# A change to a kernel

A Trainium2 kernel in raw Bass. Each change is traced through the code before it is run; then its result is given, and at the end why.

## The inputs

From the reference program:

~~~python
D_MODEL = 1024
BATCH = 1
SEQ = 256
DEPTH = 1
RET_HEADS = 8
RET_DK = 64
RET_DV = 128
RET_CHUNK = 128
DIFF_HEADS = 8
DIFF_DK = 64
DIFF_DV = 2 * DIFF_DK
Q_BLOCK = 128
EPS = 1e-6
RET_QK = RET_HEADS * RET_DK
RET_V = RET_HEADS * RET_DV
DIFF_QK = DIFF_HEADS * 2 * DIFF_DK
DIFF_V = DIFF_HEADS * DIFF_DV
IN_SPLITS = (RET_QK, RET_QK, RET_V, RET_V, DIFF_QK, DIFF_QK, DIFF_V, DIFF_V, D_MODEL, D_MODEL)
N_IN = 2 * RET_QK + 2 * RET_V + 2 * DIFF_QK + 2 * DIFF_V + 2 * D_MODEL
DEPTH_2 = 2
N_A = DEPTH_2 // 2
N_B = DEPTH_2 - N_A
N_HEADS = 16
HEAD_DIM = D_MODEL // N_HEADS
D_FF = 2816
CONV_WIDTH = 31
RMS_EPS = 1e-6
LN_EPS = 1e-5
HALF_STEP = 0.5
_drawn_inputs = setup_inputs
def setup_inputs(seed=0):
    out = dict(first_inputs(seed))
    for name, value in second_inputs(seed + 1).items():
        if name != "x":
            out[name + "_2"] = value
    return out
def setup_inputs(seed=0):
    import zlib
    import numpy as np
    out = dict(_drawn_inputs(seed))
    spreads = {}
    factors = {'ret_norm_g': 8.0,
     'diff_q_norm_g': 8.0,
     'diff_k_norm_g': 8.0,
     'diff_lq1': 200.0,
     'diff_lk1': 46.352,
     'diff_lq2': 8.0,
     'diff_lk2': 8.0,
     'diff_sub_norm_g': 8.0,
     'ffn1_norm_2': 5.305,
     'mix_norm_2': 4.666,
     'ffn2_norm_2': 6.256,
     'conv_b_pw1_2': 32.222,
     'conv_b_dw_2': 22.959,
     'conv_ln_g_2': 19.764,
     'conv_ln_b_2': 39.9,
     'conv_b_pw2_2': 28.198,
     'kv_norm_2': 18.5,
     'final_norm_2': 25.778}
    for name, (base, spread) in spreads.items():
        noise = np.random.default_rng([zlib.crc32(name.encode()), seed]).standard_normal(out[name].shape)
        drawn = base * np.exp(spread * noise) if base else spread * noise
        out[name] = __import__('jax').numpy.asarray(drawn.astype(out[name].dtype))
    for name, factor in factors.items():
        out[name] = (out[name] * factor).astype(out[name].dtype)
    return out
~~~

## The kernel

This version passes the check below. Parts that the changes do not touch are left out, as marked.

~~~python
import math
from contextlib import ExitStack
import concourse.bass as bass
from concourse import mybir
F32 = mybir.dt.float32
F32R = mybir.dt.float32r
ACT = mybir.ActivationFunctionType
ALU = mybir.AluOpType
AX = mybir.AxisListType
P = 128
T = 256
TT = T // P
D = 1024
KT = D // P
CW = 512
SLOTS = 4
AHEAD = 2
SLAB_K = 4
F = 2816
FW = CW // 2
FC = F // FW
FT = F // P
DOWN_SLABS = 2 * FT // SLAB_K
FFN_SLABS = 2 * FC + DOWN_SLABS
EPS, LN_EPS = 1e-6, 1e-5
# ... lines 26 to 29 left out
SP = 3
# ... lines 31 to 36 left out
QR, KR, VR, QD, KD, VD, GR, MR, GD, MD, WR, WD, WO = 0, 1, 2, 4, 6, 8, 10, 12, 14, 16, 18, 20, 22
W_IN_COLS = ([0, 512, 1024, 1536] + [3072, 3584, 4096, 4608, 5120, 5632] + [2048, 2560]
             + [7168, 7680] + [6144, 6656] + [8192, 8704])
# ... lines 40 to 53 left out
PLACE, SLABS = places()
# ... lines 55 to 66 left out
GROW = {n: i * KT for i, n in enumerate(GAINS)}
GROW |= {n: len(GAINS) * KT + i * CGS for i, n in enumerate(GROUP_GAINS)}
NG = len(GAINS) * KT + len(GROUP_GAINS) * CGS
RS_X, RS_F1A, RS_MIXA, RS_F2A, RS_KV, RS_MIXB, RS_F2B, RS_OUT = range(8)
# ... lines 71 to 77 left out
def build(nc, A, out):
    with ExitStack() as ctx:
        def sb(name, shape, dt=F32, to=ctx):
            return to.enter_context(nc.sbuf_tensor(name, shape, dt))
        def sem(name):
            return ctx.enter_context(nc.semaphore(name))
        raw = sb("raw", [P, SLOTS, SLAB_K * CW])
        whi = sb("whi", [P, SLOTS, SLAB_K * CW], F32R)
        wlo = sb("wlo", [P, SLOTS, SLAB_K * CW], F32R)
        h = sb("h", [P, TT, D])
        aT = sb("aT", [P, KT, 2, T], F32R)
        aT_hi, aT_lo = aT[:, :, 0, :], aT[:, :, 1, :]
        ident = sb("ident", [P, P])
        gain = sb("gain", [P, NG])
        mhalf = sb("mhalf", [P, 32])
        stats = sb("stats", [P, TT, 2, 6])
        rs = sb("rs", [P, 8, TT])
        rs_tmp = sb("rs_tmp", [P, 8, TT])
# ... lines 96 to 105 stand in the diff
        qkT_d = sb("qkT_d", [P, 2 * DH, T], to=first)
        qk_r = sb("qk_r", [P, TT, D], to=first)
        v_r = sb("v_r", [P, TT, D], to=first)
# ... lines 109 to 138 left out
        act_out = sb("act_out", [P, 2, FW // P, T], to=second)
# ... lines 140 to 143 left out
        hT_hi = sb("hT_hi", [P, FT, T], F32R, to=second)
        hT_lo = sb("hT_lo", [P, FT, T], F32R, to=second)
        kT = sb("kT", [P, KT, T], to=second)
        vS = sb("vS", [P, TT, D], to=second)
        g_out = sb("g_out", [P, D], to=second)
# ... lines 149 to 183 left out
        acc_pair = [ctx.enter_context(nc.psum_tensor(f"acc{p}", [P, TT, CW], F32)) for p in range(2)]
        acc = [[pair[:, t, :] for t in range(TT)] for pair in acc_pair]
        tp_pair = ctx.enter_context(nc.psum_tensor("tp", [P, 2, CW], F32))
        tp = [tp_pair[:, i, :] for i in range(2)]
        att_pair = ctx.enter_context(nc.psum_tensor("att", [P, 2, CW], F32))
        att = [att_pair[:, i, :] for i in range(2)]
        spair = [att_pair, acc_pair[1], tp_pair]
        landed = [sem(f"slab_landed{i}") for i in range(SLOTS)]
        hi_ready = sem("hi_ready")
        lo_ready = sem("lo_ready")
        half_done = sem("half_done")
        acc_free = sem("acc_free")
# ... lines 196 to 200 left out
        tp_ready = sem("tp_ready")
        tp_hi = sem("tp_hi")
        tp_lo = sem("tp_lo")
# ... lines 204 to 210 stand in the diff
        pool_ready = sem("pool_ready")
        gain_t = sem("gain_transposed")
        gain_ready = sem("gain_ready")
        stat_ready = sem("stat_ready")
# ... lines 215 to 217 left out
        rs_ready = sem("rs_ready")
# ... lines 219 to 237 left out
        cent = sem("centred"); sq_ready = sem("squared"); folded = sem("groups_folded")
        delta_ready = sem("mean_ready"); eps_ready = sem("variance_ready"); std_ready = sem("deviation_ready"); var_ready = sem("square_mean_ready")
        normed = sem("normed"); siluc = sem("conv_silu"); silo = sem("conv_split")
        s_score = sem("stick_scored"); s_min = sem("stick_clamped"); s_ln = sem("stick_ln")
# ... lines 242 to 248 stand in the diff
        def ffn_pair(name, c, up):
            g = PLACE[name].g
            ring = [acc_pair[(g + 1) % 2], att_pair, acc_pair[g % 2]]
# ... lines 252 to 265 left out
        SPREADS = ["ffn1a", "ffn2a", "kv", "q", "ffn2b"]
        CENTRED = [(0, 4), (4, PIVOT), (PIVOT, BY_ACT)]
        FFN_AT = {name: i for i, (name, _) in enumerate(FFNS)}
# ... lines 269 to 283 stand in the diff
                for s, (col, half) in enumerate(order):
                    cols = slice(col, col + CW)
                    load(k0 + s, rows(w, 4 * half, 2, cols), rows(w, 4 * half + 2, 2, cols))
            def gated_pair(k, wg, wu, col, half):
                load(k, rows(wg, 4 * half, 4, col), rows(wu, 4 * half, 4, col), halves=1)
            def ffn(name, wg, wu, wd):
# ... lines 290 to 292 left out
                for s in range(DOWN_SLABS):
                    parts = []
                    for q in (2 * s, 2 * s + 1):
                        n, pair = divmod(q, FT // 2)
                        parts.append(rows(wd, 2 * pair, 2, slice(n * CW, (n + 1) * CW)))
# ... lines 298 to 305 stand in the diff
            square(2 * WO, A["w_out"][0], [(c * CW, half) for c, half in order2])
            def ffn_named(name, which, layer):
                ffn(name, A[f"{which}_w_gate_2"][layer], A[f"{which}_w_up_2"][layer], A[f"{which}_w_down_2"][layer])
            ffn_named("ffn1a", "ffn1", 0)
            pw1 = A["conv_w_pw1_2"][0]
# ... lines 311 to 313 left out
            square(p2a.k, A["conv_w_pw2_2"][0], [(c * CW, half) for c, half in pair_order(2)])
            ffn_named("ffn2a", "ffn2", 0)
            square(pkv.k, A["w_kv_2"], [(c * CW, half) for c, half in KV_ORDER])
            ffn_named("ffn1b", "ffn1", 1)
            square(pq.k, A["attn_w_q_2"][0], [(c * CW, half) for c, half in pair_order(2)])
# ... lines 319 to 328 stand in the diff
            steps = [0]
            def own(ins):
                steps[0] += 1
# ... lines 332 to 341 left out
            def rsqrt(dst, src, tmp, scale, eps, done):
                own(nc.gpsimd.tensor_scalar(tmp, src, scale, eps, ALU.mult, ALU.add))
                e = mhalf[:, 0:math.prod(dst.shape[1:])]
                if len(dst.shape) == 3:
                    e = e.rearrange("p (a b) -> p a b", b=dst.shape[2])
                nc.gpsimd.tensor_tensor(dst, tmp, e, ALU.pow).then_inc(done, 1)
            def residual_rs(use):
                pool.wait_ge(stat_ready, use + 1)
                rsqrt(rs[:, use, :], rs_tmp[:, use, :], rs_tmp[:, use, :], 1.0, EPS, rs_ready)
                pool.wait_ge(rs_ready, use + 1)
# ... lines 352 to 429 left out
            for t in range(TT):
                for t2 in range(TT):
                    nc.gpsimd.affine_select(out=pick[:, t, t2, :], in_=pick[:, t, t2, :], compare_op=ALU.not_equal,
                                            fill=1.0, base=P * t2 - t, pattern=[[-2, P]],
# ... lines 434 to 444 left out
            pool.wait_ge(half_done, 2 * pq.k)
# ... lines 446 to 456 left out
                pool.wait_ge(s_sp, i + 1)
                for e in range(2):
                    causal(sp[:, i % SP, e, :], sp[:, i % SP, e, :], 0.0).then_inc(s_spm, 1)
# ... lines 460 to 469 stand in the diff
            def natural(Tx, kt, t):
                return Tx[:, kt, t * P:(t + 1) * P]
            def phase(Tx, kt, t):
                return Tx[:, kt, t:T:2]
            def part(banks, Th, Tl, slot, pos, kts, t, first_, last_, tokens=natural, split=None):
                for j, kt in enumerate(kts):
                    if split and t == 0:
                        pe.wait_ge(*split(kt))
                    cols = slice((pos + j) * CW, (pos + j + 1) * CW)
                    hi_, lo_ = whi[:, slot, cols], wlo[:, slot, cols]
                    mm_(banks[t][:, :], tokens(Th, kt, t), hi_, start=first_ and j == 0, stop=False)
                    mm_(banks[t][:, :], tokens(Tl, kt, t), hi_, start=False, stop=False)
                    last = mm_(banks[t][:, :], tokens(Th, kt, t), lo_, start=False,
                               stop=last_ and j == len(kts) - 1)
                return last
            def slab(k, g, half, Th, Tl, tokens=natural, split=None):
                if half == 0 and g >= 2:
                    pe.wait_ge(acc_free, 2 * (g - 1))
                pe.wait_ge(lo_ready, k + 1)
                for t in range(TT):
                    part(acc[g % 2], Th, Tl, k % SLOTS, 0, range(4 * half, 4 * half + 4), t,
                         half == 0, half == 1, tokens, split).then_inc(half_done, 1)
            def turned_slab(k, g, half, tiles=range(CW // P)):
                if half == 0:
                    pe.wait_ge(acc_free, 2 * (g - 1))
                pe.wait_ge(lo_ready, k + 1)
                slot = k % SLOTS
                for f in tiles:
                    bank, n = divmod(f, FW // P)
                    dst = acc[g % 2][bank][:, n * T:(n + 1) * T]
                    for j in range(SLAB_K):
                        kt = 4 * half + j
                        cols = slice(j * CW + f * P, j * CW + (f + 1) * P)
                        mm_(dst, whi[:, slot, cols], aT_hi[:, kt, :], start=half == 0 and j == 0 and n == 0,
                            stop=False, skip_group_check=True)
                        mm_(dst, whi[:, slot, cols], aT_lo[:, kt, :], start=False, stop=False,
                            skip_group_check=True)
# ... lines 507 to 510 left out
            def wide_slab(k, name, c, half):
                w = PLACE[name]
                pe.wait_ge(lo_ready, k + 1)
                slot = k % SLOTS
                for up in range(2):
                    if half == 0 and c >= 2:
                        pe.wait_ge(acc_free, 2 * (w.g + c - 1) + (up - 1) + 1)
                    for n in range(FW // P):
                        bank = ffn_pair(name, c, up)[:, n, :]
                        f = up * (FW // P) + n
                        for j in range(SLAB_K):
                            kt = 4 * half + j
                            cols = slice(j * CW + f * P, j * CW + (f + 1) * P)
# ... lines 524 to 528 left out
                    last.then_inc(half_done, 1)
# ... lines 530 to 537 left out
            def fill(b, src, kts):
                if b >= 2:
                    pe.wait_ge(tp_lo, b - 1)
                for q, kt in enumerate(kts):
                    for t in range(TT):
                        last = nc.tensor.transpose(tp[b % 2][:, q * T + t * P:q * T + (t + 1) * P],
                                                   src(kt, t), ident[:, :])
                last.then_inc(tp_ready, 1)
            def of(buf):
                return lambda kt, t: buf[:, t, kt * P:(kt + 1) * P]
            def exit_fills(b, g, half):
# ... lines 549 to 554 stand in the diff
                    pe.wait_ge(rsb_ready, SPREADS.index("kv") + 1)
                for s, (c, half) in enumerate(pair_order(FC)):
                    if s == 1:
                        exit_fills(w.b - 2, w.g - 1, 1)
                    pe.wait_ge(tp_lo, w.b - 2 if s < 2 else w.b)
# ... lines 560 to 568 left out
                ready = FC * FFN_AT[name]
                for s in range(DOWN_SLABS):
                    k = w.k + 2 * FC + s
                    g = w.g + FC + (2 * s) // FC
                    pe.wait_ge(lo_ready, k + 1)
                    n0, q0 = divmod(2 * s, FC)
                    n1, q1 = divmod(2 * s + 1, FC)
                    if n0 == n1:
                        if s == 0:
# ... lines 578 to 583 stand in the diff
                        pe.wait_ge(hid_lo, ready + q0 + 1)
                        for t in range(TT):
                            last = part(acc[g % 2], hT_hi, hT_lo, k % SLOTS, 0, range(2 * q0, 2 * q0 + 2), t,
                                        False, True)
                        last.then_inc(half_done, 1)
                        pe.wait_ge(acc_free, 2 * g)
                        for t in range(TT):
                            last = part(acc[(g + 1) % 2], hT_hi, hT_lo, k % SLOTS, 2, range(0, 2), t, True, False)
                        last.then_inc(half_done, 1)
                    if s == 6 and name != "ffn2b":
                        if name in SPREADS:
                            pe.wait_ge(rsb_ready, SPREADS.index(name) + 1)
                        exit_fills(w.b, w.g + FC, 0)
# ... lines 597 to 605 stand in the diff
                    mm_(att[e][:, 0:T], qkT_r[pr, 4 + m, 0:P], qkT_r[pr, m, :], start=True, stop=True)
                for e, pr in enumerate(parts):
                    mm_(att[e][:, T:3 * P], qkT_r[pr, 4 + m, P:T], qkT_r[pr, m, P:T], start=False, stop=True,
                        skip_group_check=True).then_inc(r_score, 1)
# ... lines 610 to 618 stand in the diff
                    split = lambda kt: (tp_lo, {WR: 4, WD: 8, WO: 12}[c] + kt // 2 + 1)
                slab(s, c, half, Th, Tl, split=split)
                if s == GAIN_STEP:
                    pe.wait_ge(gains_landed, 16 * (len(GAINS) - 1 + 2 * len(GROUP_GAINS)))
                    pe.wait_ge(tp_lo, 4)
                    nc.tensor.transpose(tp[0][:, 0:NG], gain_rows[0:NG, :], ident[0:NG, 0:NG]).then_inc(gain_t, 1)
                if 5 <= s < 9:
                    i = s - 5
                    pe.wait_ge(acc_free, 2 if i < 2 else 4)
# ... lines 628 to 636 left out
                if RET0 < s <= RET0 + RH:
                    i = s - RET0 - 1
                    pe.wait_ge(r_prob, i + 1)
                    if i == 0:
                        pe.wait_ge(acc_free, 8)
# ... lines 642 to 904 left out
        def _(act):
            A_ = nc.scalar.activation
            def cast(k, late=0):
# ... lines 908 to 914 stand in the diff
            def done(k, t):
                act.wait_ge(half_done, 2 * k + t + 1)
            def fill_hi(b, dst, kts, g=None):
                act.wait_ge(tp_ready, b + 1)
                if g is None:
                    A_(dst, tp[b % 2][:, :].rearrange("p (k n) -> p k n", n=T), ACT.Copy).then_inc(tp_hi, 1)
                    return
                for q, kt in enumerate(kts):
                    last = A_(dst[:, kt, :], tp[b % 2][:, q * T:(q + 1) * T], ACT.Copy,
                              scale=gain[:, GROW[g] + kt:GROW[g] + kt + 1])
                last.then_inc(tp_hi, 1)
            def fill_copy(b, dst):
                act.wait_ge(tp_ready, b + 1)
                src = tp[b % 2][:, 0:T]
                if len(dst.shape) == 3:
                    src = src.rearrange("p (g n) -> p g n", n=dst.shape[2])
                A_(dst, src, ACT.Copy).then_inc(tp_hi, 1)
            def exit_hi(b, half, g):
                for q in range(2):
                    kt = 4 * half + 2 * q
                    fill_hi(b + q, aT_hi, (kt, kt + 1), g)
# ... lines 936 to 945 stand in the diff
                        for t in range(TT):
                            done(2 * c + 1, t)
                            if 2 * (c - QD) + t > 0:
# ... lines 949 to 951 left out
                for c in range(GR, GR + 8):
                    if s == 2 * c + 2:
                        for t in range(TT):
                            done(2 * c + 1, t)
                            act.wait_ge(acc_free, 2 * c + t)
# ... lines 957 to 963 left out
                if RET0 <= s < RET0 + RH:
# ... lines 965 to 969 left out
                    A_(headbias[:, i % 2, :], rel[:, :], ACT.Exp, scale=LOG_GAMMA[i]).then_inc(rb_ready, 1)
                if RET0 + 1 < s <= RET0 + RH + 1:
# ... lines 972 to 974 left out
                    for t in range(TT):
                        last = A_(tp[i % 2][:, T + t * P:T + (t + 1) * P], tp[i % 2][:, t * P:(t + 1) * P], ACT.Square,
                                  accum_out=ss_r[:, t, i:i + 1])
                    last.then_inc(r_done, 1)
                if DTR0 < s <= DTR0 + 4:
                    for e in range(2):
                        i = 2 * (s - DTR0 - 1) + e
                        act.wait_ge(dt_fill, i + 1)
                        A_(qkT_d[:, 2 * i:2 * i + 2, :], att[i % 2][:, :].rearrange("p (k n) -> p k n", n=T), ACT.Copy,
                           scale=dqk_s[:, i // 4:i // 4 + 1]).then_inc(dt_done, 1)
                if DIF0 + 1 < s <= DIF0 + DH + 1:
# ... lines 986 to 989 left out
                    A_(attT[:, i % 2, :], tp[0][:, 0:3 * P], ACT.Copy).then_inc(d_trc, 1)
# ... lines 991 to 999 left out
                if s in (2 * WO - 1, 2 * WO + 1):
                    n = (s - 2 * WO + 1) // 2
                    for q in range(2):
                        kt = 4 * n + 2 * q
                        fill_hi(12 + 2 * n + q, bT_hi[:, kt:kt + 2, :], None)
# ... lines 1005 to 1010 stand in the diff
                if DIF0 < s <= DIF0 + DH:
                    i = s - DIF0 - 1
                    act.wait_ge(d_max, i + 1)
                    for j in range(2):
                        for q in range(2):
                            cols = slice(0, P) if q == 0 else slice(P, 3 * P)
                            n = 2 * j + q
                            last = A_(prob[:, j, cols], prob[:, j, cols], ACT.Exp,
                                      bias=nmx[:, i % 2, n:n + 1], accum_out=psums[:, i % 2, n:n + 1])
                    last.then_inc(d_exp, 1)
                if DIF0 + 2 < s <= DIF0 + DH + 2:
# ... lines 1022 to 1024 left out
                    for t in range(TT):
                        last = A_(tp[1][:, T + t * P:T + (t + 1) * P], tp[1][:, t * P:(t + 1) * P], ACT.Square,
                                  accum_out=ss_d[:, t, i:i + 1])
                    last.then_inc(d_done, 1)
            def ffn_act(name, use, gain_in, gain_out):
                w = PLACE[name]
                before = FC * FFN_AT[name]
                def low_products(c):
                    for up in range(2):
                        done(w.k + 2 * c + 1, up)
                        act.wait_ge(acc_free, 2 * (w.g + c))
                        A_(low_part[:, up, :, :], ffn_pair(name, c, up)[:, :, T:CW], ACT.Copy)\
                            .then_inc(low_copied, 1)
                def silu(c):
                    act.wait_ge(gate_ready, before + c + 1)
                    A_(act_out[:, c % 2, :, :], act_out[:, c % 2, :, :], ACT.Silu).then_inc(silu_made, 1)
                def hidden(c):
                    act.wait_ge(hid_ready, before + c + 1)
                    A_(hT_hi[:, 2 * c:2 * c + 2, :], hid[:, c % 2, :, :], ACT.Copy).then_inc(hid_hi, 1)
# ... lines 1044 to 1049 left out
                for s in range(4, 2 * FC):
# ... lines 1051 to 1054 left out
                        silu(s // 2 - 1)
                    cast(w.k + s + AHEAD)
                low_products(FC - 1)
                hidden(FC - 2)
# ... lines 1059 to 1064 stand in the diff
                    cast(w.k + 2 * FC + s + AHEAD)
            ffn_act("ffn1a", RS_F1A, "ffn1a", "mixa")
            def glu_sigmoid(c):
                for t in range(TT):
                    act.wait_ge(acc_free, 2 * (p1.g + c) + t + 1)
                    A_(pre[:, c % 2, t, FW:CW], pre[:, c % 2, t, FW:CW], ACT.Sigmoid).then_inc(glu_sig, 1)
# ... lines 1071 to 1083 left out
            for i in range(BY_ACT):
# ... lines 1085 to 1088 left out
                A_(y[:, i, :], att[i % 2][:, 0:P], ACT.Identity, bias=gain[:, b:b + 1]).then_inc(conv_done, 1)
# ... lines 1090 to 1129 left out
            def stick_out_hi(j):
                act.wait_ge(s_pv, j + 1)
                A_(aT_hi[:, j, :], acc[0][j % 2][:, 0:T], ACT.Copy).then_inc(s_hi, 1)
            for i in range(SH // 2 + 3):
                if i < SH // 2:
                    e = sp_raw[:, i % SP, :, :]
                    act.wait_ge(s_min, i + 1)
                    A_(e, e, ACT.Exp).then_inc(act_step, 1)
                    act.wait_ge(act_step, i + 1)
                    A_(e, e, ACT.Ln, bias=1.0).then_inc(s_ln, 1)
                if 2 <= i < SH // 2 + 2:
                    n = i - 2
                    act.wait_ge(s_arg, n + 1)
                    A_(wexp[:, n % SP, :, :], wexp[:, n % SP, :, :], ACT.Exp).then_inc(s_exp, 1)
# ... lines 1144 to 1147 left out
                if i == SH // 2 + 1:
                    cast(po.k + 2)
            for s in range(1, 4):
                if s == 3:
# ... lines 1152 to 1157 stand in the diff
            steps = [0]
            def step(ins):
                steps[0] += 1
                ins.then_inc(dve_step, 1)
            def sync():
                dve.wait_ge(dve_step, steps[0])
            def low(k):
                if k >= SLABS:
                    return
                slot = k % SLOTS
                dve.wait_ge(hi_ready, k + 1)
                V.tensor_tensor(wlo[:, slot, :], raw[:, slot, :], whi[:, slot, :].bitcast(F32), ALU.subtract)\
                    .then_inc(lo_ready, 1)
            def done(k, t):
                dve.wait_ge(half_done, 2 * k + t + 1)
            def fill_lo(b, hi_, lo_, kts, g=None):
                dve.wait_ge(tp_hi, b + 1)
                if g is None:
                    V.tensor_tensor(lo_, tp[b % 2][:, :].rearrange("p (k n) -> p k n", n=T), hi_.bitcast(F32),
                                    ALU.subtract).then_inc(tp_lo, 1)
                    return
                for q, kt in enumerate(kts):
                    last = V.scalar_tensor_tensor(lo_[:, kt, :], tp[b % 2][:, q * T:(q + 1) * T],
                                                  gain[:, GROW[g] + kt:GROW[g] + kt + 1],
                                                  hi_[:, kt, :].bitcast(F32), ALU.mult, ALU.subtract)
                last.then_inc(tp_lo, 1)
            def fill_copy(b, dst):
                dve.wait_ge(tp_hi, b + 1)
                V.tensor_copy(dst, tp[b % 2][:, T:2 * T]).then_inc(tp_lo, 1)
# ... lines 1187 to 1190 left out
            def stats_half(t, n):
                step(V.bn_stats(stats[:, t, n, :], h[:, t, n * CW:(n + 1) * CW]))
            def stats_close(use):
                sync()
                for t in range(TT):
                    step(V.bn_aggr(mv[:, t, :], stats[:, t, :, :]))
                sync()
# ... lines 1198 to 1212 stand in the diff
                    V.tensor_scalar(dst(t), acc[g % 2][t][:, :], scale[:, t:t + 1], None, ALU.mult)\
                        .then_inc(acc_free, 1)
# ... lines 1215 to 1228 stand in the diff
            for s in range(2 * FIRST_CHUNKS):
                if s == 3:
                    dve.wait_ge(rs_ready, 1)
                for c in (0, 1, 2, 3, 8, 9):
                    if s == (c + 3 if c < 2 else 2 * c + 2):
                        dst = {0: qk_r, 1: qk_r, 2: v_r, 3: v_r, 8: qk_r, 9: qk_r}[c]
# ... lines 1235 to 1242 left out
                for c in range(GR, GR + 8):
                    if s == 2 * c + 2:
                        cols = slice((c % 2) * CW, (c % 2 + 1) * CW)
                        for t in range(TT):
                            dve.wait_ge(act_read, act_base[c] + t + 1)
                            if c in (MR, MR + 1, MD, MD + 1):
                                sig = sig_r if c < GD else sig_d
                                V.tensor_scalar(sig[:, t, cols], tanhs[:, :], 0.5, 0.5, ALU.mult, ALU.add)\
                                    .then_inc(acc_free, 1)
# ... lines 1252 to 1254 left out
                            dst = gated if c < MR else v_r[:, t, cols]
# ... lines 1256 to 1275 left out
                if DIF0 < s <= DIF0 + DH:
# ... lines 1277 to 1281 left out
                    for j in range(2):
                        for q in range(2):
                            cols = slice(0, P) if q == 0 else slice(P, 3 * P)
# ... lines 1285 to 1304 left out
                for c in range(WR, WR + 4):
                    if s == 2 * c + 2:
                        cols = slice((c % 2) * CW, (c % 2 + 1) * CW)
                        for t in range(TT):
                            done(2 * c + 1, t)
                            if c < WD:
                                V.tensor_tensor(h[:, t, cols], acc[c % 2][t][:, :], sig_r[:, t, cols], ALU.mult)\
                                    .then_inc(acc_free, 1)
                            else:
                                step(V.tensor_tensor(gated, acc[c % 2][t][:, :], sig_d[:, t, cols], ALU.mult))
                                sync()
                                V.tensor_tensor(h[:, t, cols], gated, h[:, t, cols], ALU.add).then_inc(acc_free, 1)
                                dve.wait_ge(acc_free, 2 * c + t + 1)
                if s == 2 * WO + 2:
                    dve.wait_ge(x_again, 16 * TT)
                    residual(WO, 0, 1.0, lambda t: done(2 * WO + 1, t))
# ... lines 1321 to 1326 stand in the diff
                    step(V.tensor_copy(dqk_s[:, 1:2], dqk_g[:, 1:2]))
                    for i in range(2):
                        sync()
                        step(V.tensor_tensor_reduce(lprod[:, :], lvec[:, 2 * i, :], lvec[:, 2 * i + 1, :], 1.0, 0.0,
# ... lines 1331 to 1340 left out
                for c in range(QD, QD + 4):
                    if s == 2 * c + 2:
                        dst = rowbuf if c < KD else rowbuf2
                        for t in range(TT):
                            dve.wait_ge(qk_rs, 2 * (c - QD) + t + 1)
                            V.scalar_tensor_tensor(heads8(dst[:, t, (c % 2) * CW:(c % 2 + 1) * CW]),
                                                   heads8(acc[c % 2][t][:, :]), rs[:, RS_X, t:t + 1],
                                                   r_qk[:, t, c - QD, :].unsqueeze(2).to_broadcast([P, 8, DDK]),
                                                   ALU.mult, ALU.mult).then_inc(acc_free, 1)
                if DIF0 < s <= DIF0 + DH:
# ... lines 1351 to 1358 left out
                    for q in range(2):
                        cols = slice(0, P) if q == 0 else slice(P, 3 * P)
# ... lines 1361 to 1393 left out
            def ffn_dve(name, use, gain_in, gain_out, enter):
# ... lines 1395 to 1422 left out
                def hidden(c):
                    dve.wait_ge(hid_hi, before + c + 1)
                    tiles = slice(2 * c, 2 * c + 2)
                    V.tensor_tensor(hT_lo[:, tiles, :], hid[:, c % 2, :, :], hT_hi[:, tiles, :].bitcast(F32),
                                    ALU.subtract).then_inc(hid_lo, 1)
# ... lines 1428 to 1448 left out
                low(w.k + 2 * FC + AHEAD)
                multiplied(FC - 1)
                hidden(FC - 1)
                for s in range(1, DOWN_SLABS):
# ... lines 1453 to 1459 stand in the diff
            def leave_ffn(name, use):
                down = dict(FFNS)[name]
                w = PLACE[name]
                residual(w.g + FC + 1, 1, rs_down[:, down, :], lambda t: done(w.k + FFN_SLABS - 1, t))
# ... lines 1464 to 1468 left out
            def glu_bias(c, k):
                for t in range(TT):
                    done(k, t)
                    V.scalar_tensor_tensor(pre[:, c % 2, t, :], acc[(p1.g + c) % 2][t][:, :],
                                           rs_ph[:, t:t + 1], pbias[:, c, :], ALU.mult, ALU.add)\
                        .then_inc(acc_free, 1)
            def glu(c):
                for t in range(TT):
                    dve.wait_ge(glu_sig, 2 * c + t + 1)
                    V.tensor_tensor(glu_out(c).rearrange("p (g t c) -> p g t c", t=TT, c=GC)[:, :, t, :],
                                    pre[:, c % 2, t, 0:FW].rearrange("p (g c) -> p g c", c=GC),
                                    pre[:, c % 2, t, FW:CW].rearrange("p (g c) -> p g c", c=GC),
                                    ALU.mult).then_inc(glu_done, 1)
# ... lines 1482 to 1640 left out
            for i in range(SH // 2 + 4):
# ... lines 1642 to 1658 left out
                if 2 <= i < SH // 2 + 2:
# ... lines 1660 to 1663 left out
                    V.scalar_tensor_tensor(wexp[:, n % SP, :, :], spair[n % SP][:, :, 0:3 * P], 0.0,
                                           cmask[:, :].unsqueeze(1).to_broadcast([P, 2, 3 * P]),
                                           ALU.min, ALU.add).then_inc(s_arg, 1)
# ... lines 1667 to 1670 left out
            for s in range(4):
                if s == 2:
                    residual(po.g, 0, 1.0, lambda t: done(po.k + 2, t), tp)
                if s == 3:
                    exit_lo(po.b, 0, "ffn2b")
                low(po.k + s + AHEAD)
            def leave_o():
                residual(po.g + 1, 1, 1.0, lambda t: done(po.k + 3, t), att)
# ... lines 1679 to 1705 stand in the diff
        "ffn2_w_down_2", "conv_w_pw1_2", "conv_b_pw1_2", "conv_w_dw_2", "conv_b_dw_2", "conv_ln_g_2",
        "conv_ln_b_2", "conv_w_pw2_2", "conv_b_pw2_2", "kv_norm_2", "w_kv_2", "attn_w_q_2", "attn_w_o_2",
        "final_norm_2"]
# ... lines 1709 to 1723 left out
~~~

## The check

Each version is built for the chip and then run in the instruction-level simulator with its race detector on. The run must end, and the outputs must be finite and agree with the reference within bounds. A version can fail by a data race, a semaphore race, a deadlock, NaN or inf, wrong values, a read of memory that it has not written, or a refusal by the build. The simulator fills memory that was never written with NaN and refuses most reads of bytes that still belong to an earlier tile.

## Change 1, to the kernel above

~~~diff
--- before.py
+++ after.py
@@ -96,10 +96,14 @@
         rs_down = sb("rs_down", [P, 8, TT])
         rs_half = sb("rs_half", [P, TT])
         mv = sb("mv", [P, TT, 2])
+        last_ss = sb("last_ss", [P, TT, 3])
+        last_sum = sb("last_sum", [P, TT])
+        last_std = sb("last_std", [P, TT])
+        last_scale = sb("last_scale", [P, TT])
         msq = sb("msq", [P, TT])
         dqk_g = sb("dqk_g", [P, 2])
         dqk_s = sb("dqk_s", [P, 2])
-        sb("align", [P, 112])
+        sb("align", [P, 100])
         first = ExitStack()
         rowbuf = sb("rowbuf", [P, TT, D], to=first)
         rowbuf2 = sb("rowbuf2", [P, TT, D], to=first)
@@ -204,7 +208,8 @@
         norm_g_landed = sem("norm_g_landed")
         gains_landed = sem("other_gains_landed")
         small_landed = sem("small_vectors_landed")
-        x_landed = sem("x_landed")
+        x_left = sem("x_left_landed"); x_right = sem("x_right_landed")
+        top_landed = sem("first_top_landed"); top_hi = sem("first_top_high"); top_lo = sem("first_top_low")
         x_again = sem("x_again")
         conv_dma = sem("conv_dma")
         gout_landed = sem("gout_landed")
@@ -242,7 +247,10 @@
         s_sp = sem("stick_softplus"); s_spm = sem("stick_masked"); s_cum = sem("stick_cumulated")
         s_exp = sem("stick_exped"); s_arg = sem("stick_log_weights"); s_pv = sem("stick_multiplied")
         s_hi = sem("stick_out_high"); s_lo = sem("stick_out_low")
-        out_ready = sem("out_ready")
+        out_ready = sem("right_out_ready"); out_left = sem("left_out_ready")
+        last_done = sem("last_columns_done"); last_res = sem("last_residual_ready"); last_sq = sem("last_squares_summed")
+        left_by_g = sem("left_weighted"); sum_ready = sem("square_sum_ready"); last_dev = sem("last_deviation_ready")
+        last_rs = sem("last_scale_ready")
         out_landed = sem("out_landed")
         def glu_out(c):
             return act_out[:, c % 2, :, :].rearrange("p f n -> p (f n)")
@@ -269,15 +277,18 @@
         block = ctx.enter_context(nc.Block())
         @block.sync
         def _(sp_):
-            for t in range(TT):
-                sp_.dma_start(h[:, t, :], A["x"][0, t * P:(t + 1) * P, :]).then_inc(x_landed, 16)
+            def x_half(n, landed_):
+                cols = slice(n * CW, (n + 1) * CW)
+                for t in range(TT):
+                    sp_.dma_start(h[:, t, cols], A["x"][0, t * P:(t + 1) * P, cols]).then_inc(landed_, 16)
+            x_half(0, x_left)
             def load(k, top, bottom, halves=2):
                 if k >= SLOTS:
                     sp_.wait_ge(lo_ready, k - SLOTS + 1)
                 for q, src in enumerate((top, bottom)):
                     dst = raw[:, k % SLOTS, :].rearrange("p (k n) -> p k n", n=CW)
                     dst = dst[:, 2 * q:2 * q + 2, :] if halves == 2 else dst[:, :, q * FW:(q + 1) * FW]
-                    sp_.dma_start(dst, src).then_inc(landed[k % SLOTS], 16)
+                    sp_.dma_start(dst, src).then_inc(top_landed if (k, q) == (0, 0) else landed[k % SLOTS], 16)
             def rows(w, kt, nkt, col, width=CW):
                 return w[kt * P:(kt + nkt) * P, col].rearrange("(k p) n -> p k n", p=P)
             def square(k0, w, order):
@@ -298,8 +309,9 @@
                     load(k0 + 2 * FC + s, *parts)
             w_in = A["w_in"][0]
             start = pair_order(18)
-            square(0, w_in, [(W_IN_COLS[c], half) for c, half in start[:4]])
-            square(4, w_in, [(W_IN_COLS[c], half) for c, half in start[4:]])
+            square(0, w_in, [(W_IN_COLS[c], half) for c, half in start[:1]])
+            x_half(1, x_right)
+            square(1, w_in, [(W_IN_COLS[c], half) for c, half in start[1:]])
             order2 = plain_order(2)
             square(2 * WR, A["ret_w_o"][0], [(c * CW, half) for c, half in order2])
             square(2 * WD, A["diff_w_o"][0], [(c * CW, half) for c, half in order2])
@@ -319,10 +331,8 @@
             square(po.k, A["attn_w_o_2"][0], [(c * CW, half) for c, half in pair_order(2)])
             ffn_named("ffn2b", "ffn2", 1)
             for t in range(TT):
-                for n in range(2):
-                    cols = slice(n * CW, (n + 1) * CW)
-                    sp_.wait_ge(out_ready, 2 * t + n + 1)
-                    sp_.dma_start(out[0, t * P:(t + 1) * P, cols], h[:, t, cols]).then_inc(out_landed, 16)
+                sp_.wait_ge(out_ready, t + 1)
+                sp_.dma_start(out[0, t * P:(t + 1) * P, CW:D], h[:, t, CW:D]).then_inc(out_landed, 16)
             sp_.wait_ge(out_landed, 16 * 2 * TT)
         @block.gpsimd
         def _(pool):
@@ -460,10 +470,6 @@
             residual_rs(RS_F2B)
             pool.dma_start(g_out[:, :], A["final_norm_2"].rearrange("(a n) -> a n", a=1)
                            .to_broadcast([P, D])).then_inc(gout_landed, 16)
-            for t in range(TT):
-                pool.wait_ge(stat_ready, RS_OUT + t + 1)
-                tile = rs_tmp[:, RS_OUT, t:t + 1]
-                rsqrt(rs[:, RS_OUT, t:t + 1], tile, tile, 1.0, EPS, rs_ready)
         @block.tensor
         def _(pe):
             mm_ = nc.tensor.matmul
@@ -549,6 +555,17 @@
                 pe.wait_ge(acc_free, 2 * g + 2)
                 for q in range(2):
                     fill(b + q, of(h), range(4 * half + 2 * q, 4 * half + 2 * q + 2))
+            def last_columns(slot, bank, kt0):
+                for n in range(2):
+                    to = slice(n * FW, (n + 1) * FW)
+                    for j in range(SLAB_K):
+                        cols = slice(j * CW + n * FW, j * CW + (n + 1) * FW)
+                        hi_, lo_ = natural(hT_hi, kt0 + j, 1), natural(hT_lo, kt0 + j, 1)
+                        mm_(bank[:, to], hi_, whi[:, slot, cols], start=False, stop=False, skip_group_check=n == 1)
+                        mm_(bank[:, to], lo_, whi[:, slot, cols], start=False, stop=False, skip_group_check=n == 1)
+                        last = mm_(bank[:, to], hi_, wlo[:, slot, cols], start=False, stop=j == SLAB_K - 1,
+                                   skip_group_check=n == 1)
+                    last.then_inc(last_done, 1)
             def ffn_pe(name):
                 w = PLACE[name]
                 if name == "ffn1b":
@@ -578,6 +595,9 @@
                             pe.wait_ge(acc_free, 2 * (g - 1) + 1)
                         pe.wait_ge(hid_lo, ready + q1 + 1)
                         for t in range(TT):
+                            if name == "ffn2b" and s == DOWN_SLABS - 1 and t == 1:
+                                last_columns(k % SLOTS, acc[g % 2][t], 2 * q0)
+                                break
                             part(acc[g % 2], hT_hi, hT_lo, k % SLOTS, 0, range(2 * q0, 2 * q0 + 4), t,
                                  q0 == 0, q1 == FC - 1).then_inc(half_done, 1)
                     else:
@@ -597,9 +617,14 @@
             pe.wait_ge(pool_ready, 1)
             pe.wait_ge(norm_g_landed, 16)
             nc.tensor.transpose(att[0][:, 0:KT], gain_rows[0:KT, :], ident[0:KT, 0:KT]).then_inc(gain_t, 1)
-            pe.wait_ge(x_landed, 32)
-            for b in range(4):
+            def stay_busy(n):
+                for _ in range(n):
+                    mm_(att[1][:, 0:P], ident[:, :], ident[:, :], start=True, stop=True)
+            stay_busy(10)
+            pe.wait_ge(x_left, 32)
+            for b in range(2):
                 fill(b, of(h), (2 * b, 2 * b + 1))
+            stay_busy(10)
             def ret_scores(m):
                 parts = [slice(RDK * e, RDK * (e + 1)) for e in range(2)]
                 for e, pr in enumerate(parts):
@@ -610,9 +635,19 @@
             first_order = pair_order(18) + [(c, half) for c in range(18, 24) for half in range(2)]
             for s, (c, half) in enumerate(first_order):
                 Th, Tl = (aT_hi, aT_lo) if c < WR or WD <= c < WO else (bT_hi, bT_lo)
-                if s in (0, 1):
-                    pe.wait_ge(tp_lo, 2)
-                elif s == 2:
+                if s == 0:
+                    for q, (made, needed) in enumerate(((top_lo, 1), (lo_ready, 1))):
+                        pe.wait_ge(tp_lo, q + 1)
+                        pe.wait_ge(made, needed)
+                        for t in range(TT):
+                            last = part(acc[0], aT_hi, aT_lo, 0, 2 * q, (2 * q, 2 * q + 1), t, q == 0, False)
+                            if q == 1:
+                                last.then_inc(half_done, 1)
+                    pe.wait_ge(x_right, 32)
+                    for b in range(2, 4):
+                        fill(b, of(h), (2 * b, 2 * b + 1))
+                    continue
+                if s == 2:
                     pe.wait_ge(tp_lo, 4)
                 split = None
                 if c in (WR, WD, WO):
@@ -908,7 +943,7 @@
                 if k >= SLABS:
                     return
                 slot = k % SLOTS
-                act.wait_ge(landed[slot], 32 * (k // SLOTS + 1))
+                act.wait_ge(landed[slot], 32 * (k // SLOTS + 1) - (16 if slot == 0 else 0))
                 if k >= SLOTS:
                     act.wait_ge(half_done, 2 * (k - SLOTS + 1) + late)
                 A_(whi[:, slot, :], raw[:, slot, :], ACT.Copy).then_inc(hi_ready, 1)
@@ -936,10 +971,14 @@
             act.dma_start(gain_rows[0:KT, :], A["norm_g"][0].rearrange("(k p) -> k p", p=P)).then_inc(norm_g_landed, 16)
             nc.scalar.preload_act_table_set("exp_and_others")
             act.wait_ge(gain_ready, 1)
-            for k in range(2):
-                for b in (2 * k, 2 * k + 1):
-                    fill_hi(b, aT_hi, (2 * b, 2 * b + 1), "norm_g")
-                cast(k)
+            for b in range(2):
+                fill_hi(b, aT_hi, (2 * b, 2 * b + 1), "norm_g")
+            top, bottom = slice(0, SLAB_K * CW // 2), slice(SLAB_K * CW // 2, SLAB_K * CW)
+            act.wait_ge(top_landed, 16)
+            A_(whi[:, 0, top], raw[:, 0, top], ACT.Copy).then_inc(top_hi, 1)
+            act.wait_ge(landed[0], 16)
+            A_(whi[:, 0, bottom], raw[:, 0, bottom], ACT.Copy).then_inc(hi_ready, 1)
+            cast(1)
             for s in range(2 * FIRST_CHUNKS):
                 for c in range(QD, QD + 4):
                     if s == 2 * c + 2:
@@ -1005,6 +1044,9 @@
                 if s == 2 * FIRST_CHUNKS - 1:
                     exit_hi(16, 0, "ffn1a")
                 cast(s + AHEAD)
+                if s == 0:
+                    for b in range(2, 4):
+                        fill_hi(b, aT_hi, (2 * b, 2 * b + 1), "norm_g")
                 if s == LAM_STEP:
                     act.wait_ge(lsum_ready, 1)
                     A_(lexp[:, :], lpair[:, :], ACT.Exp).then_inc(lexp_ready, 1)
@@ -1059,6 +1101,8 @@
                 silu(FC - 1)
                 cast(w.k + 2 * FC + AHEAD)
                 hidden(FC - 1)
+                if not gain_out:
+                    nc.scalar.preload_act_table_set("sqrt_and_others")
                 for s in range(1, DOWN_SLABS):
                     if s == 7 and gain_out:
                         exit_hi(w.b, 0, gain_out)
@@ -1152,6 +1196,34 @@
                     exit_hi(po.b, 0, "ffn2b")
                 cast(po.k + s + AHEAD)
             ffn_act("ffn2b", RS_F2B, "ffn2b", None)
+            squared = [act_out[:, t, :, :].rearrange("p f n -> p (f n)") for t in range(TT)]
+            def sum_squares(t, i, cols):
+                to = slice(cols.start % CW, cols.start % CW + cols.stop - cols.start)
+                A_(squared[t][:, to], h[:, t, cols], ACT.Square, scale=D ** -0.5,
+                   accum_out=last_ss[:, t, i:i + 1]).then_inc(last_sq, 1)
+            def deviation(t, i, n):
+                act.wait_ge(sum_ready, t + 1)
+                act.wait_ge(last_sq, n)
+                A_(last_std[:, t:t + 1], last_ss[:, t, i:i + 1], ACT.Sqrt, bias=last_sum[:, t:t + 1]).then_inc(last_dev, 1)
+            def left_out(t):
+                act.wait_ge(last_rs, t + 1)
+                A_(h[:, t, 0:CW], h[:, t, 0:CW], ACT.Copy, scale=last_scale[:, t:t + 1]).then_inc(out_left, 1)
+                act.wait_ge(out_left, t + 1)
+                act.dma_start(out[0, t * P:(t + 1) * P, 0:CW], h[:, t, 0:CW]).then_inc(out_landed, 16)
+            left = PLACE["ffn2b"].g + FC
+            for t in range(TT):
+                act.wait_ge(acc_free, 2 * left + t + 1)
+                sum_squares(t, 0, slice(0, CW))
+            act.wait_ge(last_res, 1)
+            sum_squares(0, 1, slice(CW, D))
+            deviation(0, 1, 3)
+            act.wait_ge(last_res, 2)
+            sum_squares(1, 1, slice(CW, CW + FW))
+            left_out(0)
+            act.wait_ge(last_res, 3)
+            sum_squares(1, 2, slice(CW + FW, D))
+            deviation(1, 2, 5)
+            left_out(1)
         @block.vector
         def _(dve):
             V = nc.vector
@@ -1198,15 +1270,16 @@
                 step(V.tensor_tensor(msq[:, :], mv[:, :, 0], mv[:, :, 0], ALU.mult))
                 sync()
                 V.tensor_tensor(rs_tmp[:, use, :], msq[:, :], mv[:, :, 1], ALU.add).then_inc(stat_ready, 1)
-            def residual(g, n, scale, ready, banks=None):
+            def residual(g, n, scale, ready, banks=None, summed_here=True):
                 for t in range(TT):
                     ready(t)
                     cols = h[:, t, n * CW:(n + 1) * CW]
                     by = scale if isinstance(scale, float) else scale[:, t:t + 1]
                     V.scalar_tensor_tensor(cols, (banks or acc[g % 2])[t][:, :], by, cols, ALU.mult, ALU.add)\
                         .then_inc(acc_free, 1)
-                    dve.wait_ge(acc_free, 2 * g + t + 1)
-                    stats_half(t, n)
+                    if summed_here:
+                        dve.wait_ge(acc_free, 2 * g + t + 1)
+                        stats_half(t, n)
             def out_scaled(dst, g, k, scale):
                 for t in range(TT):
                     done(k, t)
@@ -1215,14 +1288,16 @@
             dve.wait_ge(gain_t, 1)
             V.tensor_copy(gain[:, 0:KT], att[0][:, 0:KT]).then_inc(gain_ready, 1)
             dve.wait_ge(gain_ready, 1)
-            for k in range(2):
-                for b in (2 * k, 2 * k + 1):
-                    fill_lo(b, aT_hi, aT_lo, (2 * b, 2 * b + 1), "norm_g")
-                low(k)
+            for b in range(2):
+                fill_lo(b, aT_hi, aT_lo, (2 * b, 2 * b + 1), "norm_g")
+            for part_, made, sig in ((slice(0, SLAB_K * CW // 2), top_hi, top_lo),
+                                     (slice(SLAB_K * CW // 2, SLAB_K * CW), hi_ready, lo_ready)):
+                dve.wait_ge(made, 1)
+                V.tensor_tensor(wlo[:, 0, part_], raw[:, 0, part_], whi[:, 0, part_].bitcast(F32), ALU.subtract)\
+                    .then_inc(sig, 1)
             for t in range(TT):
-                for n in range(2):
-                    stats_half(t, n)
-            stats_close(RS_X)
+                stats_half(t, 0)
+            low(1)
             def heads8(v):
                 return v.rearrange("p (g d) -> p g d", d=DDK)
             sig_r, sig_d = rowbuf2, qkT_r[:, :, :].rearrange("p (t a) n -> p t (a n)", t=TT)
@@ -1321,6 +1396,12 @@
                 if s == 2 * FIRST_CHUNKS - 1:
                     exit_lo(16, 0, "ffn1a")
                 low(s + AHEAD)
+                if s == 0:
+                    for b in range(2, 4):
+                        fill_lo(b, aT_hi, aT_lo, (2 * b, 2 * b + 1), "norm_g")
+                    for t in range(TT):
+                        stats_half(t, 1)
+                    stats_close(RS_X)
                 if s == LAM_STEP:
                     dve.wait_ge(small_landed, 16 * 8)
                     step(V.tensor_scalar(dqk_s[:, 0:1], dqk_g[:, 0:1], DDK ** -0.5, None, ALU.mult))
@@ -1453,7 +1534,8 @@
                     if s == 6:
                         dve.wait_ge(rs_down_ready, use + 1)
                         residual(w.g + FC, 0, rs_down[:, use, :],
-                                 lambda t: dve.wait_ge(half_done, 2 * (w.k + 2 * FC + 5) + 1))
+                                 lambda t: dve.wait_ge(half_done, 2 * (w.k + 2 * FC + 5) + 1),
+                                 summed_here=name != "ffn2b")
                     if s == 7 and gain_out:
                         exit_lo(w.b, 0, gain_out)
                     low(w.k + 2 * FC + s + AHEAD)
@@ -1679,27 +1761,37 @@
                 stats_close(RS_F2B)
             ffn_dve("ffn2b", RS_F2B, "ffn2b", None, leave_o)
             w = PLACE["ffn2b"]
-            for t in range(TT):
-                done(w.k + FFN_SLABS - 1, t)
-                cols = h[:, t, CW:D]
-                step(V.scalar_tensor_tensor(cols, acc[(w.g + FC + 1) % 2][t][:, :],
-                                            rs_down[:, RS_F2B, t:t + 1], cols, ALU.mult, ALU.add))
-                sync()
-                stats_half(t, 1)
-                sync()
-                step(V.bn_aggr(mv[:, t, :], stats[:, t, :, :]))
-                sync()
-                step(V.tensor_tensor(msq[:, t:t + 1], mv[:, t, 0:1], mv[:, t, 0:1], ALU.mult))
-                sync()
-                V.tensor_tensor(rs_tmp[:, RS_OUT, t:t + 1], msq[:, t:t + 1], mv[:, t, 1:2], ALU.add)\
-                    .then_inc(stat_ready, 1)
+            bank = acc[(w.g + FC + 1) % 2]
+            def last_residual(t, cols):
+                to = h[:, t, cols]
+                V.scalar_tensor_tensor(to, bank[t][:, cols.start - CW:cols.stop - CW], rs_down[:, RS_F2B, t:t + 1], to,
+                                       ALU.mult, ALU.add).then_inc(last_res, 1)
+            def inverse(t):
+                dve.wait_ge(last_dev, t + 1)
+                V.reciprocal(last_scale[:, t:t + 1], last_std[:, t:t + 1]).then_inc(last_rs, 1)
+                dve.wait_ge(last_rs, t + 1)
             dve.wait_ge(gout_landed, 16)
             for t in range(TT):
-                dve.wait_ge(rs_ready, RS_OUT + t + 1)
-                for n in range(2):
-                    cols = slice(n * CW, (n + 1) * CW)
-                    V.scalar_tensor_tensor(h[:, t, cols], h[:, t, cols], rs[:, RS_OUT, t:t + 1], g_out[:, cols],
-                                           ALU.mult, ALU.mult).then_inc(out_ready, 1)
+                dve.wait_ge(last_sq, t + 1)
+                V.tensor_tensor(h[:, t, 0:CW], h[:, t, 0:CW], g_out[:, 0:CW], ALU.mult).then_inc(left_by_g, 1)
+            V.tensor_scalar(last_sum[:, 0:1], last_ss[:, 0, 0:1], EPS, None, ALU.add).then_inc(sum_ready, 1)
+            done(w.k + FFN_SLABS - 1, 0)
+            last_residual(0, slice(CW, D))
+            dve.wait_ge(last_done, 1)
+            last_residual(1, slice(CW, CW + FW))
+            inverse(0)
+            right = h[:, 0, CW:D]
+            V.scalar_tensor_tensor(right, right, last_scale[:, 0:1], g_out[:, CW:D], ALU.mult, ALU.mult)\
+                .then_inc(out_ready, 1)
+            dve.wait_ge(last_sq, 4)
+            V.scalar_tensor_tensor(last_sum[:, 1:2], last_ss[:, 1, 0:1], EPS, last_ss[:, 1, 1:2], ALU.add, ALU.add)\
+                .then_inc(sum_ready, 1)
+            dve.wait_ge(last_done, 2)
+            last_residual(1, slice(CW + FW, D))
+            inverse(1)
+            right = h[:, 1, CW:D]
+            V.scalar_tensor_tensor(right, right, last_scale[:, 1:2], g_out[:, CW:D], ALU.mult, ALU.mult)\
+                .then_inc(out_ready, 1)
 _INS = ["x", "norm_g", "w_in", "ret_norm_g", "ret_w_o", "diff_q_norm_g", "diff_k_norm_g", "diff_lq1", "diff_lk1",
         "diff_lq2", "diff_lk2", "diff_sub_norm_g", "diff_w_o", "w_out", "ffn1_norm_2", "ffn1_w_gate_2",
         "ffn1_w_up_2", "ffn1_w_down_2", "mix_norm_2", "ffn2_norm_2", "ffn2_w_gate_2", "ffn2_w_up_2",
~~~

### Trace

**1. The diff, hunk by hunk.**
- SBUF: `last_ss` (6 floats), `last_sum`, `last_std`, `last_scale` (2 each); `align` goes from 112 to 100 floats.
- Semaphores: `x_landed` is split into `x_left` and `x_right`; `top_*`, `out_left`, `last_*`, `sum_ready`, `left_by_g` are new.
- SP: x loads as column halves; slab 0's top half signals `top_landed`; right x follows slab 0; the final stores cover only the right half.
- Pool: the `RS_OUT` rsqrt is removed.
- PE: `last_columns` for the last down slab, `stay_busy` on `att[1]`, slab 0 split in two, fills 2 and 3 moved after it.
- ACT: slab 0 cast in two halves, `cast` threshold less 16 for slot 0, fills 2 and 3 moved, sqrt table preload, new tail.
- DVE: slab 0's low part in two halves, statistics moved, `residual` gains `summed_here`, new tail.

**2. Space and names.** Added floats: 6+2+2+2 = 12, and `align` loses 12, so the raw byte sum is unchanged. Allocator rounding is not printed. Each new buffer is written before it is read, as steps 6 and 7 trace.

**3. Slab 0's counts.** Does `landed[0]` still match? Slab 0 gives it only the bottom DMA, 16, and `act.wait_ge(landed[0], 16)` takes that. Slab 4 adds 32, making 48; `cast(4)` waits for 32*2-16 = 48. Slab 8 gives 80, against 96-16 = 80. `hi_ready` is 1 after the bottom and 2 after `cast(1)`; `low(1)` waits for 2. `lo_ready` is 1 after the bottom difference, and SP's `load(4)` waits for that. DVE is strict FIFO, so the top difference has gone first. `top` is columns 0:1024, which is what q = 0 loads with `halves == 2`. Counts agree.

**4. Slab 0 on PE.** Is any operand early? q = 0 waits `tp_lo` 1 and `top_lo` 1 and uses kt 0,1 at pos 0; fill 0 makes those. q = 1 waits `tp_lo` 2 and `lo_ready` 1 and uses kt 2,3 at pos 2. `start` holds only for q = 0, j = 0, in each of banks `acc[0][0]` and `acc[0][1]`. `half_done` rises twice, as `slab` would raise it. Fills 2 and 3 wait `x_right` 32 and, inside `fill`, `tp_lo` 1 and 2. Slab 2 then waits `tp_lo` 4.

Can this form a cycle? ACT does fills 0 and 1, both casts, `cast(1)`, `cast(2)`, then fills 2 and 3. DVE does `low(2)` on `hi_ready` 3, then `fill_lo` 2 and 3. PE reaches its fills after needing only `lo_ready` 1. SP issues loads 1 to 3 with no wait. The chain advances. `continue` skips the rest of trip 0; `GAIN_STEP` is defined in left-out lines, so whether it could be 0 is not shown.

**5. Warm-up and statistics.** `stay_busy` writes `att[1]` while DVE copies gain out of `att[0]`: separate banks by `att_pair[:, i, :]`. `ident` is covered by the earlier `pool_ready` wait. `stats_half(t, 0)` follows `fill_lo`, whose `tp_hi` leads back to PE's `x_left` wait. `stats_half(t, 1)` leads back to `x_right` the same way. `stats_close(RS_X)` still precedes DVE's wait at s = 3.

**6. ACT's tail.** `sum_squares(t, 0, ...)` waits `acc_free` 2*left+t+1, raised by the s = 6 residual. Does its scratch `act_out` still have a reader? `multiplied(FC - 1)` comes before that residual on DVE, so the wait covers it. `last_sq` rises 1, 2 (left sums), 3 (tile 0 right), 4 and 5 (tile 1 quarters). The scale D^-0.5, squared, gives 1/D. Tile 0: `last_sum` = ss0+EPS, Sqrt adds ss1. Tile 1: ss0+EPS+ss1, Sqrt adds ss2. The sums are complete.

`left_out` waits `last_rs`, raised by a reciprocal later than the `left_by_g` multiplies in DVE order. `out_landed` gets two ACT stores and two SP stores, 64 = 16*2*TT.

**7. DVE's tail, same-engine reads.** The right scaling of tile 0 reads h written by `last_residual(0, ...)`. Is that write waited for? `inverse(0)` waits `last_dev` 1, and ACT took `last_res` 1 before producing it. Tile 1 closes by `last_res` 3 and `last_dev` 2. `last_scale` is waited through `last_rs`. No cycle: `last_residual(1, first)` precedes `inverse(0)`, and ACT needs `last_res` 2 only after `deviation(0)`.

**8. The last slab on PE.** DOWN_SLABS = 11, FC = 11; s = 10 gives 2s = 20, n0 = n1 = 1, q0 = 9, q1 = 10, g = w.g+12. Tile 0 goes through `part` and raises `half_done` to 2*(w.k+FFN_SLABS-1)+1, the value of `done(..., 0)`. Tile 1 goes to `last_columns(slot, acc[g % 2][1], 18)`, kt 18 to 21, all accumulating. No printed wait needs the missing `half_done`.

`bank` is one PSUM bank: `acc_pair` is [P, TT, 512] fp32, 2 KiB per tile. n = 0 runs 12 matmuls into columns 0:256 and raises `last_done` to 1. n = 1 runs 12 more into columns 256:512 of the same bank, with nothing waited between.

**9. Who touches that bank meanwhile?** DVE does `dve.wait_ge(last_done, 1)` and then `last_residual(1, slice(CW, CW + FW))`, reading `bank[1][:, 0:256]` on all 128 partitions. Does anything hold PE's n = 1 group until that read ends, or the read until the group ends? `last_columns` contains no `wait_ge`. The DVE wait asks only for the first increment; `last_done` 2 is asked for later, before the third residual. So the two are unordered.

The columns are disjoint, but the Trainium skill's PSUM page says a TensorE write and a VectorE read in one bank and quadrant collide even at disjoint columns, that hardware neither arbitrates nor stalls, and that guarding must be by bank and quadrant. Both accesses cover all four quadrants.

Could timing keep them apart? DVE's 512-column residual of tile 0 starts once tile 0 is finished, while PE runs 12 matmuls of 256 columns; DVE then waits for `last_done` 1. Twelve more matmuls, at least about 107 ns each when warm, follow that increment. The read starts inside that span.

The printed kernel elsewhere serialises such sharing: DVE's `fill_copy` waits `tp_hi` before reading columns T:2T of a bank whose 0:T ACT reads, with no data passing between them.

**10. Remaining places.** The last residual reads 256:512 after `last_done` 2, when PE has finished. `last_residual(0, ...)` reads bank 0 while PE writes bank 1, which is separate. The operands are legal: one PSUM tensor input per VectorE instruction, [P,1] scalars in fp32. How the group check treats n = 0's narrower region inside the open group is not printed.

**11. Weighing.** The head of the kernel and the tail's semaphore arithmetic close. What remains is the unordered pair in step 9: TensorE writing columns 256:512 and VectorE reading columns 0:256 of `acc[(w.g + FC + 1) % 2][1]`, met near the end of the run and overlapping on the estimated schedule. The forecast is a PSUM bank conflict reported as a data race. The doubt is whether the detector judges by bank or only by bytes; by bytes alone the version would likely pass.

Verdict before the run: it fails with a data race (chance of passing: 30 in 100).

### Result

The version failed with a data race.

~~~text
PsumBankConflict: PSUM bank conflict (core 0): DVE READ(acc1) and the earlier PE WRITE(acc1) both use PSUM bank 3, partitions 0-31, and nothing orders them: the earlier instruction is PE instruction #6860 and engine DVE is only synchronized with PE instructions through #6848.
Prior Instruction I-8572 :  PE Matmult out=[dt.float32@acc1_set+768:[[1024, 128], [1, 256]]] in=[dt.float32r@wlo_set+7936:[[8192, 128], [1, 256]], dt.float32r@hT_hi_set+5504:[[5632, 128], [1, 128]]] start_tensor_calc=False stop_tensor_calc=True tile_size=(128, 128) tile_position=(0, 0)  update:S[last_columns_done]++1
Current Instruction I-12100 : DVE TensorScalarPtr wait:S[last_columns_done]>=1 out=[dt.float32@h_set+1536:[[2048, 128], [1, 256]]] in=[dt.float32@acc1_set+512:[[1024, 128], [1, 256]], dt.float32@rs_down_set+13:[[16, 128], [1, 1]], dt.float32@h_set+1536:[[2048, 128], [1, 256]]] op0=AluOpType.mult reverse0=False op1=AluOpType.add reverse1=False apply_transpose=False is_tensor_scalar_addr=False is_scalar_tensor_tensor=True is_tensor_tensor_scan=False negate_second_output=False  update:S[last_residual_ready]++1
~~~

## Trying a fix

Step 9 found this: DVE I-12100 reads acc1+512 after last_columns_done>=1, while PE I-8572 (#6860) writes acc1+768 in the same bank 3; DVE is synchronized only through #6848. The first quarter's wait must cover both increments, since a PE-side wait would need another semaphore.

~~~diff
--- before.py
+++ after.py
@@ -1778,5 +1778,5 @@
             done(w.k + FFN_SLABS - 1, 0)
             last_residual(0, slice(CW, D))
-            dve.wait_ge(last_done, 1)
+            dve.wait_ge(last_done, 2)
             last_residual(1, slice(CW, CW + FW))
             inverse(0)
~~~

Both last_done increments come from PE groups that wait for nothing after their slab is ready, so the larger count is reached and DVE reads bank 3 only after PE's last write. No buffer or count changes, and the later wait becomes redundant. ACT still gets last_res 1 before it makes last_dev 1. The remaining risk is a fault in the new tail that the stop hid; its traced waits close, so a pass is likely. Chance of passing: 88 in 100.

The patched version passed the check.

The run confirms that waiting for `last_done` 2 cures the fault; the patched version was not run on a chip. It gives up the first quarter's overlap with the second column group, and DVE order also holds tile 0's inverse and right scaling behind that wait. The cause's "would need another semaphore" is false: PE could wait for the existing `last_res` 2 between the two column groups, so the first quarter's wait need not cover both increments. The forecast's "wait for nothing after their slab is ready" omits `pe.wait_ge(hid_lo, ready + q1 + 1)`.

## Why change 1 failed

The deciding rule is the Trainium skill's, on its PSUM page: TensorE and VectorE are kept apart by bank × 32-partition quadrant, whatever the columns. Before the change, `done(w.k + FFN_SLABS - 1, t)` held each tile's read until `part` had issued and finished its last matmul into that tile's bank. A chip would be harmed where VectorE's read of columns 0:256 overlaps the second group's matmuls: for such an overlap that page measures `PSUM_COLLISION` and mostly wrong data in the read. No chip was run.

The trace in hindsight. The forecast was right, and step 9 decided it.

Step 4 says "needing only `lo_ready` 1"; slab 0 also waits `tp_lo` 1 and 2 and `top_lo` 1, and the fills wait `x_right` 32. Those waits are met, so its conclusion stands.

Settled: the detector judges by bank (step 11), and the run accepted the group flags (step 10), which the patched version leaves as they were. Step 9's timing is an estimate that the message does not need. Step 6 rested on the left-out body of `multiplied`, step 5 on what `pool_ready` covers, and step 4 on left-out `GAIN_STEP` and `pair_order`; the patched version passed with all three unchanged.

To carry over. When a change splits an accumulation into column groups with a semaphore step each, so that VectorE or ScalarE can start on the first group, check that a wait orders that access against every later TensorE write to the same PSUM bank and quadrant: disjoint columns do not separate them.
